# A change to a kernel

A Trainium2 kernel in raw Bass. Each change is traced through the code before it is run; then its result is given, and at the end why.

## The inputs

From the reference program:

~~~python
D_MODEL = 1024
BATCH = 1
SEQ = 512
DEPTH = 2
EPS = 1e-6
HEAD_DIM = 64
BRANCH_W = 512
N_BRANCH = 4
HG_HEADS = 8
HG_DK = 64
HG_DV = 64
HG_CHUNK = 64
MLA_HEADS = 8
MLA_Q_RANK = 256
MLA_KV_RANK = 128
MLA_NOPE = 64
MLA_ROPE = 32
MLA_V = 64
ROPE_BASE = 10000.0
MAX_POS_OFFSET = 4096
DIFF_HEADS = 4
DIFF_QK = 64
DIFF_V = 128
SWA_Q_HEADS = 8
SWA_KV_HEADS = 2
SWA_WINDOW = 128
Q_BLOCK = 128
N_EXPERTS = 16
N_GROUPS = 4
TOP_K = 2
D_FF_EXPERT = 256
IN_SPLITS = (
    HG_HEADS * HG_DK, HG_HEADS * HG_DK, HG_HEADS * HG_DV, HG_HEADS * HG_DV,
    MLA_Q_RANK, MLA_KV_RANK, MLA_ROPE,
    DIFF_HEADS * 2 * DIFF_QK, DIFF_HEADS * 2 * DIFF_QK, DIFF_HEADS * DIFF_V,
    SWA_Q_HEADS * HEAD_DIM, SWA_KV_HEADS * HEAD_DIM, SWA_KV_HEADS * HEAD_DIM,
    N_BRANCH * D_MODEL,
)
N_IN = sum(IN_SPLITS)
SPLIT_POINTS = tuple(sum(IN_SPLITS[:i + 1]) for i in range(len(IN_SPLITS) - 1))
kernel_name = 'hybrid_gated_hgrn2_mla_diff_swa_moe'
~~~

The reference program's inputs, by name, type and shape:

~~~text
x: float32 [1, 512, 1024]
c: float32 [1, 1024]
positions: int32 [1, 512]
ada_w: float32 [2, 1024, 6144]
ada_b: float32 [2, 6144]
norm_mix: float32 [2, 1024]
norm_ffn: float32 [2, 1024]
w_in: float32 [2, 1024, 8864]
hg_lb_logits: float32 [2, 512]
hg_onorm: float32 [2, 64]
mla_q_norm: float32 [2, 256]
mla_kv_norm: float32 [2, 128]
mla_w_uq: float32 [2, 256, 768]
mla_w_ukv: float32 [2, 128, 1024]
mla_qk_norm: float32 [2, 2, 96]
diff_qk_norm: float32 [2, 2, 64]
diff_lam: float32 [2, 4, 64]
diff_onorm: float32 [2, 128]
swa_qk_norm: float32 [2, 2, 64]
swa_sinks: float32 [2, 8]
w_branch: float32 [2, 4, 512, 1024]
w_out: float32 [2, 1024, 1024]
router_w: float32 [1024, 16]
router_bias: float32 [16]
moe_w_gate: float32 [2, 16, 1024, 256]
moe_w_up: float32 [2, 16, 1024, 256]
moe_w_down: float32 [2, 16, 256, 1024]
~~~

## The kernel

This version passes the check below. Parts that the changes do not touch are left out, as marked.

~~~python
import math
from contextlib import ExitStack, contextmanager
import numpy as np
import concourse.bass as bass
from concourse import mybir
from concourse.alu_op_type import AluOpType as ALU
F32, F32R, I32 = mybir.dt.float32, mybir.dt.float32r, mybir.dt.int32
ACT = mybir.ActivationFunctionType
AX = mybir.AxisListType.X
P = 128
D, S, DEPTH = 1024, 512, 2
NT, NC = S // P, D // P
EPS = 1e-6
HEADS, HD = 8, 64
QR, KVR, NOPE, ROPE = 256, 128, 64, 32
# ... lines 16 to 18 left out
BW, NB = 512, 4
NE, NG, FF = 16, 4, 256
PER = NE // NG
SLOT = 2048
RING = 4
GATES = 32
# ... lines 25 to 43 left out
ROW_AT = {}
# ... lines 45 to 49 left out
class Program:
    def __init__(self, eng, name, rate):
        self.eng, self.name, self.rate = eng, name, rate
        self.count, self.frames = {}, []
    def value(self, kind, sem, less=0):
        key = kind, sem.name
        v, fixed = None, self.count.get(key, 0) + (sem.name.rstrip("0123456789") in PRIMED) - less
        path = ()
        for loop, i, before in self.frames:
# ... lines 59 to 67 left out
    def mark(self, sem, n=1):
        key = "seen", sem.name
        self.count[key] = self.count.get(key, 0) + n
    def next(self, sem, n=1):
        self.mark(sem, n)
        return self.value("seen", sem)
    def so_far(self, sem):
        return self.value("seen", sem)
    def gives(self, sem, n=1):
        key = "sent", sem.name
        self.count[key] = self.count.get(key, 0) + n
        return n
    def given(self, sem, less=0):
        return self.value("sent", sem, less)
    @contextmanager
    def loop(self, name, n):
# ... lines 84 to 89 left out
        for key, c in done.items():
            self.rate[self.name, path, key] = c
            self.count[key] = self.count.get(key, 0) + c * n
class Sweep:
# ... lines 94 to 97 left out
    def head(self, n):
        h = n % self.per_tile
        return (h % 2) * 4 + h // 2 if self.kind == "swa" else h
# ... lines 101 to 104 left out
    def banks(self, n):
        return (6, 7) if self.kind == "diff" else (6 + n % 2,)
    def blocks(self, n):
        t = self.tile(n)
# ... lines 109 to 121 stand in the diff
    return [("ada", 4 * s + u + i) for i in range(2)]
RING_ORDER = ([("ada", n) for n in range(8)] + [(c, u) for c in ("hf", "hq", "hi", "hg") for u in range(2)]
# ... lines 124 to 132 stand in the diff
    n, j = divmod(l * len(RING_ORDER) + RING_ORDER.index(key), RING)
    return j, n
def split_place(l, key):
# ... lines 136 to 139 left out
AFTER = {("c", 0): ("c", 2), ("hg_y", 0): ("c", 3), ("up", 0): ("c", 4), ("turn", 0): ("c", 5), ("turn", 2): ("gate", 5),
         ("d", 0): ("d", 2), ("d", 1): ("gate", 7), ("d", 2): ("gate", 8)}
AFTER_UNIT = {"mla": {6: ("gate", 6), 18: ("d", 0)},
              "diff": {4: ("gate", 9), 7: ("gate", 10), 10: ("gate", 11), 13: ("gate", 12)},
              "swa": {1: ("gate", 13), 9: ("gate", 14), 17: ("gate", 15)}}
AFTER_SWEEP = {"mla": ("d", 1)}
LOW_AFTER = dict(AFTER)
LOW_AFTER["up", 1], LOW_AFTER["up", 3] = LOW_AFTER.pop(("turn", 0)), LOW_AFTER.pop(("turn", 2))
# ... lines 148 to 156 left out
def strewn(lag):
    units = NT * (LEVELS + 1)
    at = {}
    for i, key in enumerate([("gate", 1), ("gate", 2), ("gate", 3), ("gate", 4), ("c", 0), ("c", 1)]):
# ... lines 161 to 164 left out
def build(nc, a, out, rate):
    with ExitStack() as ctx:
# ... lines 167 to 172 left out
        ring = sb("ring", RING, SLOT)
        WH = sb("WH", 2, SLOT)
        X = sb("X", NC, S)
# ... lines 176 to 178 left out
        TM = sb("TM", NT, 1024)
        CM = sb("CM", NT, 416)
        DQK = sb("DQK", NT, 1024)
# ... lines 182 to 215 left out
        done = sb("done", 4)
# ... lines 217 to 240 left out
        spare = sb("spare", D)
        ps = ctx.enter_context(nc.psum_tensor("ps", [P, 8, 512], F32))
        def signal(name):
            return ctx.enter_context(nc.semaphore(name))
        def signals(name, n=2):
            return [signal(f"{name}{i}") for i in range(n)]
        filled, emptied, handed = (signals(n, 8) for n in ("filled", "emptied", "handed"))
        slot_loaded, slot_used = (signals(n, RING) for n in ("slot_loaded", "slot_used"))
# ... lines 249 to 252 left out
        expert_loaded, over_loaded = signals("expert_loaded", SLOTS), signals("over_loaded", AHEAD)
        (rows_gathered, rows_used, turned, turn_copied, gate_up_done, hidden_ready, down_done,
         y_ready, y_stored, mixed, mixed_turned) = (signals(n) for n in (
# ... lines 256 to 268 stand in the diff
         h_copied, h_stored,
# ... lines 270 to 276 stand in the diff
             "normed", "gained", "rowmax_ready", "probs_ready", "x_ready",
             "h_copied", "h_stored", "routed", "expert_used", "silu_ready", "hidden_turned",
             "hidden_copied", "first_scaled", "mixed_used", "scaled", "summed", "act_high", "act_ready"))
        waited = signal("waited")
        h_dram = nc.dram_tensor("h_rows", (S, D), F32).ap()
        gate_dram = nc.dram_tensor("gate_logits", (GATES // 4, P, 4, S), F32).ap()
        x_dram = nc.dram_tensor("x_cols", (P, NC * S), F32).ap()
        y_dram = nc.dram_tensor("y_rows", (2 * S, D), F32).ap()
        block = ctx.enter_context(nc.Block())
        def row(name, lo=0, n=None):
            at, w = ROW_AT[name]
            return rows[:, at + lo:at + lo + (w if n is None else n)]
# ... lines 289 to 294 left out
        def heads(ap, n):
            return ap.rearrange("p (h d) -> p h d", h=n)
        def flat(ap):
            return ap.rearrange("p a b -> p (a b)")
# ... lines 299 to 322 left out
        swa_sq = flat(TM8[:, 5:7])[:, 0:640]
        sc = flat(SC[:, :, :])
        rt, rg = heads(sc[:, 3 * S:3 * S + 6 * NT * NE], 6), heads(sc[:, 3 * S + 6 * NT * NE:3 * S + 6 * NT * (NE + NG)], 6)
        ang, angk = SC[:, 1, 0:NT * HALF].rearrange("p (t h) -> p t h", t=NT), SC[:, 2, 0:2 * NT * HALF].rearrange(
            "p (a t h) -> p a t h", a=2, t=NT)
        y_tok = {"mla": Y[:, 3], "diff": flat(DQK[:, 0:2]).rearrange("p (t s) -> p t s", t=NT),
                 "swa": flat(DQK[:, 2:4]).rearrange("p (t s) -> p t s", t=NT)}
        probs = [[SC[:, 2 * i + j] for j in range(2)] for i in range(2)]
        probsT = [heads(SC[:, 4 + i], NT) for i in range(2)]
# ... lines 332 to 335 left out
        low = [rounded("ring", j * SLOT, SLOT) for j in range(RING)]
        Hc, Mc = ([x[:, k] for k in range(NC)] for x in (H, M3))
        M_r = chunks(rounded("M16", 0, NC * S))
        gates_out = {"hgrn": [sqkv[:, i * S:(i + 1) * S] for i in range(2)]}
# ... lines 340 to 345 stand in the diff
        w_ukv = [flat(Y[:, 1])[:, 1536:2048], SC[:, 5]]
        experts = ([flat(Y[:, b]) for b in range(NB)] + [ring[:, j] for j in range(RING)]
                   + [flat(x[:, 2 * i:2 * i + 2]) for x in (TM, DQK) for i in range(2)])
        h_tok = [sqkv[:, t * D:(t + 1) * D] for t in range(3)] + [flat(DVt[:, :, :])[:, 0:D]]
        rows_in = [M16[:, i * D:(i + 1) * D] for i in range(2)]
        rows_T = [heads(M16[:, (2 + i) * D:(3 + i) * D], NC) for i in range(2)]
        onehot = heads(sc[:, 0:2 * S], 2 * NT)
        where = [heads(sc[:, 2 * S + i * 2 * NT * BLOCKS:2 * S + (i + 1) * 2 * NT * BLOCKS], 2 * NT)
                 for i in range(2)]
        place_of, whole = heads(sc[:, 5 * S:5 * S + 2 * NT * NE], 2), heads(sc[:, 5 * S + 128:5 * S + 320], 3)
# ... lines 356 to 359 left out
        hidden_T = heads(sc[:, 4 * S:4 * S + FF], 2)
        y_rows = flat(CM[:, :, :])[:, 0:D], spare[:, 0:D]
        y_two = [heads(flat(Y[:, t]), 2) for t in range(NT)]
        acc = spare[:, 0:D], sc[:, 4 * S:]
# ... lines 364 to 367 left out
        def norm_of(step, t):
            if step == "hg_norm":
                return hgO[:, t], SC[:, 0], HEADS, HD
            if step == "c_norm":
                w, at = ((QR, 0), (KVR, QR))[t]
# ... lines 373 to 381 left out
        def _(eng):
            p = Program(eng, "sp", rate)
            def alone():
                eng.sem_inc(waited, 1)
            xd = a["x"].rearrange("b (t p) d -> p (b t) d", p=P)
            for t in range(NT):
                eng.dma_start(xin[:, t], xd[:, t]).then_inc(inputs_loaded, p.gives(inputs_loaded, 16))
            eng.dma_start(rw[:, :, :], a["router_w"].rearrange("(k p) e -> p k e", p=P)).then_inc(
                inputs_loaded, p.gives(inputs_loaded, 16))
            due = {}
            def gate_store(n):
                kind = max((k for k in FIRST_GATE if FIRST_GATE[k] <= n), key=FIRST_GATE.get)
                eng.wait_ge(gates_copied, p.next(gates_copied))
                alone()
                eng.dma_start(gate_dram[n // 4, :, n % 4], gates_out[kind][n % 2]).then_inc(
                    gates_stored[n % 2], p.gives(gates_stored[n % 2], 16))
            def load(key, parts):
                j, n = ring_place(l, key)
                for c in due.pop(n * RING + j - RING, ()):
                    gate_store(c)
                eng.wait_ge(slot_used[j], n + 1)
                alone()
                for dst, src in parts(j):
                    eng.dma_start(dst, src).then_inc(slot_loaded[j], p.gives(slot_loaded[j], 16))
            def layer(name, i):
                ap = a[name][bass.ds(i, 1)]
                return ap.rearrange("a b c -> (a b) c") if len(ap.shape) == 3 else ap
            def cols(w, c0, n):
                def parts(j):
                    src = w.rearrange("(k p) n -> p k n", p=P)
                    dst = ring[:, j, 0:NC * n].rearrange("p (k n) -> p k n", k=NC)
                    for h in range(4):
                        yield dst[:, 2 * h:2 * h + 2], src[:, 2 * h:2 * h + 2, bass.ds(c0, n)]
                return parts
            for l in range(DEPTH):
                eng.wait_ge(params_used, p.so_far(params_used))
                p.mark(params_used)
                for name, w in ROWS:
                    src = a[name][bass.ds(l, 1)]
                    if len(src.shape) == 3:
                        src = src.rearrange("a b c -> a (b c)")
                    eng.dma_start(row(name), src.partition_broadcast(P).rearrange("p a w -> p (a w)")).then_inc(
                        params_loaded, p.gives(params_loaded, 16))
                for lo, name, n in ((0, "ada_b", 48), (48, "norm_mix", NC), (56, "norm_ffn", NC)):
                    eng.dma_start(pcols[lo:lo + n, :],
                                         a[name][bass.ds(l, 1)].rearrange("a (k p) -> (a k) p", p=P)).then_inc(
                        params_loaded, p.gives(params_loaded, 16))
                w_in = layer("w_in", l)
                def branch(q):
                    def parts(j):
                        src = a["w_branch"][bass.ds(l, 1), q % NB].rearrange("a (k p) n -> p (a k) n", p=P)
# ... lines 433 to 438 stand in the diff
                    if key == ("c", 2):
                        eng.wait_ge(stage_done, p.next(stage_done))
# ... lines 441 to 471 stand in the diff
                        if kind == "gate":
                            j, n = ring_place(l, key)
                            due[n * RING + j] = (2 * i, 2 * i + 1)
                        load(key, cols(w_in, COL[FIRST[kind]] + i * 256, KVR + ROPE if kind == "ckv" else 256))
                p.mark(gates_used, 2)
                def expert(b, m):
                    s = (3 * b + m) % SLOTS
                    name = ("moe_w_gate", "moe_w_up", "moe_w_down")[m]
                    w = a[name].rearrange("l e (p k) n -> l e p (k n)", p=P)[bass.ds(l, 1), b]
                    eng.dma_start(experts[s], w.rearrange("a p x -> (a p) x")).then_inc(
                        expert_loaded[s], p.gives(expert_loaded[s], 16))
                eng.wait_ge(stage_done, p.next(stage_done))
                alone()
                for n in (*range(NB), *range(NB + RING, SLOTS)):
                    expert(n // 3, n % 3)
                for n in range(NB, NB + RING):
                    j = n - NB
                    eng.wait_ge(slot_used[j], len(range(j, (l + 1) * len(RING_ORDER), RING)) + 1)
                    alone()
# ... lines 491 to 510 left out
        def _(eng):
            p = Program(eng, "pe", rate)
            for sem in (*slot_used, *sq_used, *qk_used, *attn_used, *tile_used, *split_used):
                eng.sem_inc(sem, 1)
            def alone():
                eng.sem_inc(waited, 1)
            owed = []
            def later(sem):
                owed.append(sem)
# ... lines 520 to 522 left out
            def mm(o, lhsT, rhs, start=True, stop=True, last=False, transpose=False):
# ... lines 524 to 527 left out
                if owed and not last:
                    ins.then_inc(owed[0], p.gives(owed.pop(0)))
                return ins
            def turn(o, src, k=P, last=False):
# ... lines 532 to 535 left out
            def slot(key):
                j, n = ring_place(l, key)
                eng.wait_ge(slot_loaded[j], 64 * (n + 1))
# ... lines 539 to 557 left out
            def tokens(key, n=256, banks=(0, 2, 1, 3), order=range(NT)):
# ... lines 559 to 566 left out
                for sem in used:
                    later(sem)
            def features(key, banks, ready=None):
# ... lines 570 to 572 left out
                for n in range(2 * NC):
                    m, k = divmod(n, NC) if ready is None else (n % 2, n // 2)
                    if ready is not None and m == 0:
                        eng.wait_ge(h_ready, ready[k])
# ... lines 577 to 581 left out
                for sem in used:
                    later(sem)
            def gates(kind, n, units):
# ... lines 585 to 590 left out
                for at in range(lo, hi):
# ... lines 592 to 599 left out
                    if k == NC - 1:
                        ins.then_inc(gates_done, p.gives(gates_done))
                        if c % 2:
                            for sem in used:
                                later(sem)
            eng.wait_ge(constants_ready, p.next(constants_ready))
            eng.wait_ge(inputs_loaded, p.next(inputs_loaded, 80))
# ... lines 607 to 640 left out
            held = {}
# ... lines 642 to 683 left out
            def chunk_outputs(pr):
# ... lines 685 to 689 left out
                for c in range(NT):
# ... lines 691 to 693 left out
                    for h in range(2):
                        last = c == 3 and h == 1
                        ins = mm(o[:, h * HD:(h + 1) * HD], attnT[pr % 2][h][:, c], TM[:, c, pr * P + h * HD:pr * P + (h + 1) * HD], c == 0, c == 0 or h == 1, last=last)
                        if last:
                            ins.then_inc(filled[b], p.gives(filled[b]))
                            p.mark(emptied[b])
# ... lines 700 to 706 stand in the diff
                        last = k == 1
                        ins = mm(bank(f, 384), cT[:, k, tt(t)], w_uq[:, k, f * 384:(f + 1) * 384], k == 0, k == 1, last=last)
                        if last:
# ... lines 710 to 716 left out
            def mla_turn(t):
                qk = heads(qk_tile[t % 2], 2 * HEADS)
# ... lines 719 to 786 left out
            def section(b, s=0):
                free(b)
                eng.wait_ge(summed, p.next(summed))
# ... lines 790 to 795 left out
            def do(step, i):
# ... lines 797 to 828 left out
                elif step == "swa_turn":
                    eng.wait_ge(gained, p.next(gained, 4))
                    for t in range(NT):
# ... lines 832 to 839 left out
                        turn(ps[:, 3, 0:P], SQKV[:, t, 512:640], last=True).then_inc(
# ... lines 841 to 851 left out
            for l in range(DEPTH):
                free(0)
                eng.wait_ge(params_loaded, p.next(params_loaded, 48 + 16 * len(ROWS)))
                alone()
                turn(ps[:, 0, 0:NCOLP], pcols[0:NCOLP, :], k=NCOLP, last=True).then_inc(
# ... lines 857 to 860 left out
                for s in range(2):
                    section(1, s)
                ready = [p.next(h_ready) for _ in range(NC)]
# ... lines 864 to 876 left out
                    chunk_outputs(pr)
                later(stage_done)
                eng.wait_ge(gates_copied, p.next(gates_copied))
# ... lines 880 to 885 stand in the diff
                for g in range(2):
                    for br in range(NB):
                        wb, used = slot(("branch", g * NB + br))
                        wb = heads(wb, 4)
                        for j in range(4):
                            m = MERGE_BANKS[((g * NB + br) * 4 + j) % 3]
# ... lines 892 to 896 left out
                        later(used)
                        if g * NB + br in (3, 6):
                            section(4)
                ready = fresh()
                later(stage_done)
                for u in range(4):
                    *w, used = weights(("out", u))
# ... lines 904 to 910 left out
                    for sem in used:
                        later(sem)
# ... lines 913 to 915 left out
                for k in range(NC):
                    eng.wait_ge(h_ready, p.next(h_ready))
# ... lines 918 to 1063 left out
        def _(eng):
            p = Program(eng, "act", rate)
            def split_high(key, parts=None):
                j, n = ring_place(l, key)
                i, m = split_place(l, key)
                size, at = split_size(key), 0
                if parts is None or parts == 0:
                    eng.wait_ge(slot_loaded[j], 64 * (n + 1))
                    eng.wait_ge(split_used[i], m + 1)
                if parts is not None:
                    size, at = SLOT // 4, SLOT // 4 * parts
                act(high[i][:, at:at + size], ring[:, j, at:at + size], ACT.Copy).then_inc(
                    high_ready[i], p.gives(high_ready[i], 4 if parts is None else 1))
            def acts_high(src, dst, after=None):
                for x, y in zip(src, dst):
                    if after is not None:
                        eng.wait_ge(after, p.next(after))
                    act(y, x, ACT.Copy).then_inc(act_high, p.gives(act_high))
            for b in (2, 3, 6, 7):
                eng.sem_inc(emptied[b], 1)
                eng.sem_inc(handed[b], 1)
# ... lines 1085 to 1101 stand in the diff
            eng.wait_ge(scalar_step, p.given(scalar_step))
            act(lbw[:, 1], lbw[:, 1], ACT.Ln, bias=consts[:, 1:2]).then_inc(tables_ready, p.gives(tables_ready))
            eng.wait_ge(setup_ready, p.next(setup_ready))
# ... lines 1105 to 1117 left out
            def feature_norm(ready=False):
                for c in range(NC):
# ... lines 1120 to 1126 left out
                    act(SC[:, i], X[:, c], ACT.Square).then_inc(sq_ready[i], p.gives(sq_ready[i]))
                eng.wait_ge(filled[2], p.next(filled[2]))
                act(SC[:, 2], bank(2), ACT.Ln, scale=1.0 / D, bias=consts[:, 0:1]).then_inc(
# ... lines 1130 to 1132 left out
            def shift(at, to, sem):
                for c in range(NC):
                    eng.wait_ge(scaled, p.next(scaled))
                    act(to[c], H[:, c], ACT.Identity, bias=mod[:, at + c:at + c + 1]).then_inc(sem, p.gives(sem))
# ... lines 1137 to 1181 left out
            def do(step_, i):
# ... lines 1183 to 1208 left out
                elif step_ == "up":
# ... lines 1210 to 1212 left out
                    for f in range(2):
# ... lines 1214 to 1218 left out
                        act(heads(mlaV[:, i, f * 256:(f + 1) * 256], 4), kv[:, :, NOPE:], ACT.Copy).then_inc(
# ... lines 1220 to 1245 left out
            for l in range(DEPTH):
                exp_and_ln()
                eng.wait_ge(x_ready, p.so_far(x_ready))
                eng.dma_start(x_dram, flat(X[:, :, :])).then_inc(x_spilled, p.gives(x_spilled, 16))
                feature_norm()
                eng.wait_ge(lamsum_ready, p.next(lamsum_ready))
                act(lams[:, 2:4], lams[:, 0:2], ACT.Exp).then_inc(lamexp_ready, p.gives(lamexp_ready))
                for u in range(2):
                    split_high(("hf", u))
                eng.wait_ge(x_spilled, p.given(x_spilled))
                shift(0, H_hi, h_high)
                for u in range(2):
                    split_high(("hq", u))
                L, fb, kf = flat(hgO), flat(hgB), flat(hgK)
                eng.wait_ge(decay_step, p.next(decay_step))
                act(L, fb, ACT.Abs).then_inc(scalar_step, p.gives(scalar_step))
                eng.wait_ge(scalar_step, p.given(scalar_step))
                act(L, L, ACT.Exp, scale=-1.0).then_inc(scalar_step, p.gives(scalar_step))
                eng.wait_ge(scalar_step, p.given(scalar_step))
                act(L, L, ACT.Ln, bias=consts[:, 1:2]).then_inc(log_ready, p.gives(log_ready))
                eng.wait_ge(decay_step, p.next(decay_step))
                act(kf, kf, ACT.Exp).then_inc(k_ready, p.gives(k_ready))
                split_high(("hi", 0))
                eng.wait_ge(decay_step, p.next(decay_step))
# ... lines 1270 to 1273 left out
                act(L, L, ACT.Ln, bias=consts[:, 1:2]).then_inc(log_ready, p.gives(log_ready))
# ... lines 1275 to 1282 left out
                for u in range(2):
                    for t in range(NT):
                        b = 2 + t % 2
                        eng.wait_ge(filled[b], p.next(filled[b]))
                        act(TM[:, t, 512 + u * 256:512 + (u + 1) * 256], bank(b, 256), ACT.Silu).then_inc(
# ... lines 1288 to 1334 left out
                for g in range(2):
                    for br in range(NB):
                        q = g * NB + br
                        eng.wait_ge(gates_loaded[q % 2], p.next(gates_loaded[q % 2], 16))
                        act(gates_in[q % 2], gates_in[q % 2], ACT.Sigmoid).then_inc(gates_ready, p.gives(gates_ready))
# ... lines 1340 to 1357 left out
                eng.wait_ge(h_ready, p.given(h_ready))
# ... lines 1359 to 1400 left out
            for t in range(NT):
                eng.wait_ge(handed[1], p.next(handed[1]))
                eng.dma_start(out.rearrange("b (t p) d -> p (b t) d", p=P)[:, t], xin[:, t]).then_inc(
                    out_stored, p.gives(out_stored, 16))
            eng.wait_ge(out_stored, p.given(out_stored))
        @block.vector
        def _(eng):
            p = Program(eng, "dve", rate)
            def acts_low(src, dst, hi):
# ... lines 1410 to 1439 stand in the diff
                    emptied[b], p.gives(emptied[b]))
            for b in (0, 1, 4, 5):
                eng.sem_inc(emptied[b], 1)
                eng.sem_inc(handed[b], 1)
            for sem in (params_used, x_ready):
                eng.sem_inc(sem, 1)
# ... lines 1446 to 1452 stand in the diff
            eng.wait_ge(vector_step, p.given(vector_step))
            v.scalar_tensor_tensor(out=lbw[:, 1], in0=lbw[:, 0], scalar=-1.0, in1=lbw[:, 0],
                                          op0=ALU.mult, op1=ALU.max).then_inc(
# ... lines 1456 to 1503 left out
            for c in range(NC):
                eng.wait_ge(filled[c % 2], p.next(filled[c % 2]))
                v.tensor_copy(X[:, c], bank(c % 2)).then_inc(
                    (handed if c == NC - 1 else emptied)[c % 2], p.gives((handed if c == NC - 1 else emptied)[c % 2]))
            def feature_norm(scale_at, norm_at, low=False):
# ... lines 1509 to 1512 left out
                for c in range(NC):
                    v.scalar_tensor_tensor(out=H[:, c], in0=X[:, c], scalar=gain[:, c:c + 1], in1=SC[:, 2],
                                           op0=ALU.mult, op1=ALU.mult).then_inc(scaled, p.gives(scaled))
                    if low and c:
                        h_low(c - 1)
                if low:
                    h_low(NC - 1)
            def h_low(c):
                eng.wait_ge(h_high, p.next(h_high))
                v.scalar_tensor_tensor(out=H_lo[c], in0=H[:, c], scalar=mod[:, c:c + 1], in1=H_hi[c].bitcast(F32),
                                       op0=ALU.add, op1=ALU.subtract).then_inc(h_ready, p.gives(h_ready))
            def head_norm(x, tmp, n, d):
                x = x if len(x.shape) == 3 else heads(x, n)
                eng.wait_ge(squares_ready, p.next(squares_ready))
                tmp = tmp if len(tmp.shape) == 3 else heads(tmp, n)
# ... lines 1528 to 1536 left out
            def rowmax(s, n):
                t, h, w = s.tile(n), s.head(n), len(s.blocks(n)) * P
                bs = s.banks(n)
                for i, b in enumerate(bs):
                    eng.wait_ge(filled[b], p.next(filled[b]))
                    if s.kind == "swa":
# ... lines 1543 to 1574 left out
            def tile_out(s, t):
# ... lines 1576 to 1590 left out
                v.tensor_tensor(heads(dst, HEADS), bank3(b, HEADS, HD), spread(lrec[:, :], HD), ALU.mult).then_inc(
# ... lines 1592 to 1633 left out
            for l in range(DEPTH):
# ... lines 1635 to 1637 left out
                eng.wait_ge(params_loaded, p.next(params_loaded, 48 + 16 * len(ROWS)))
# ... lines 1639 to 1662 left out
                eng.wait_ge(lamexp_ready, p.next(lamexp_ready))
# ... lines 1664 to 1681 left out
                v.tensor_scalar(flat(hgK), flat(fb), -1.0, 0.0, ALU.mult, ALU.min).then_inc(
                    decay_step, p.gives(decay_step))
                eng.wait_ge(log_ready, p.next(log_ready))
# ... lines 1685 to 1692 left out
                v.tensor_tensor(flat(fb), flat(fb), flat(hgO), ALU.subtract).then_inc(
# ... lines 1694 to 1698 left out
                v.memset(flat(DQK[:, 0:2]), 0.0).then_inc(vector_step, p.gives(vector_step))
                v.memset(DQK[:, 3], 0.0).then_inc(vector_step, p.gives(vector_step))
                eng.wait_ge(log_ready, p.next(log_ready))
# ... lines 1702 to 1790 left out
                held = None
                for g in range(2):
                    for br in range(NB):
                        q = g * NB + br
                        eng.wait_ge(gates_ready, p.next(gates_ready))
                        for j in range(4):
# ... lines 1797 to 1799 left out
                            gate = gates_in[q % 2][:, j * S:(j + 1) * S]
# ... lines 1801 to 1803 left out
                            else:
                                eng.wait_ge(added[j % 2], p.so_far(added[j % 2]))
                                p.mark(added[j % 2])
# ... lines 1807 to 1816 stand in the diff
                        v.memset(done[:, 2:3], 0.0).then_inc(gates_used, p.gives(gates_used))
                        if q == 0:
                            v.memset(done[:, 3:4], 0.0).then_inc(params_used, p.gives(params_used))
                        if q in (3, 6):
                            section(4, (3 + q // 3) * NC)
# ... lines 1822 to 1824 left out
                eng.wait_ge(x_back, p.next(x_back, 16))
                for c in range(NC):
                    i = c % 2
                    eng.wait_ge(filled[i], p.next(filled[i]))
                    v.scalar_tensor_tensor(out=X[:, c], in0=bank(i), scalar=mod[:, 2 * NC + c:2 * NC + c + 1],
                                                     in1=X[:, c], op0=ALU.mult, op1=ALU.add).then_inc(
# ... lines 1831 to 1997 left out
        def _(eng):
            p = Program(eng, "pool", rate)
            def split_low(key, parts=None):
                j = ring_place(l, key)[0]
                i, m = split_place(l, key)
                size, at = split_size(key), 0
                if parts is not None:
                    size, at = SLOT // 4, SLOT // 4 * parts
                eng.wait_ge(high_ready[i], 4 * m + (4 if parts is None else parts + 1))
# ... lines 2007 to 2012 left out
            def alone():
                eng.sem_inc(waited, 1)
# ... lines 2015 to 2032 left out
            for lv in range(LEVELS):
                h = 1 << lv
                n = P // (2 * h)
                up = lmask[:, lv].rearrange("p (n a h) -> p n a h", n=n, a=2)[:, :, 1]
                eng.memset(up, 1.0).then_inc(pool_step, p.gives(pool_step))
# ... lines 2038 to 2092 left out
            def do(step_, i):
                if step_ == "hg_norm":
                    for t in range(NT):
                        o = hgO[:, t]
                        gains([(heads(o, HEADS), repeat(row("hg_onorm"), HEADS))],
                              lambda: eng.tensor_tensor(o, o, TM[:, t, 512:1024], ALU.mult).then_inc(
# ... lines 2099 to 2126 left out
            for l in range(DEPTH):
                p.mark(handed[2])
                eng.wait_ge(rows_ready, p.next(rows_ready))
# ... lines 2130 to 2232 left out
    for _ in range(2):
# ... lines 2234 to 2237 left out
~~~

## The check

Each version is built for the chip and then run in the instruction-level simulator with its race detector on. The run must end, and the outputs must be finite and agree with the reference within bounds. A version can fail by a data race, a semaphore race, a deadlock, NaN or inf, wrong values, a read of memory that it has not written, or a refusal by the build. The simulator fills memory that was never written with NaN and refuses most reads of bytes that still belong to an earlier tile.

## Change 1, to the kernel above

~~~diff
--- before.py
+++ after.py
@@ -109,13 +109,13 @@
         return list(range(max(t - 1, 0) if self.kind == "swa" else 0, t + 1))
 MLA, DIFF, SWA = Sweep("mla", HEADS), Sweep("diff", DH), Sweep("swa", HEADS)
 SCHEDULE = [("hg_norm", 0), ("c", 0), ("ada", 0), ("c", 1), ("hg_y", 0), ("c_norm", 0), ("ada", 1), ("c", 2),
-            ("section", 2), ("c_turn", 0), ("up", 0), ("c", 3), ("up", 1), ("turn", 0), ("c", 4),
-            ("up", 2), ("turn", 1), ("up", 3), ("turn", 2), ("ada", 2), ("c", 5), ("turn", 3),
+            ("c_turn", 0), ("up", 0), ("c", 3), ("up", 1), ("turn", 0), ("c", 4),
+            ("up", 2), ("turn", 1), ("up", 3), ("turn", 2), ("section", 2), ("ada", 2), ("c", 5), ("turn", 3),
             ("sweep", MLA), ("dif_norm", 0), ("d", 0), ("dif_norm", 1), ("ada", 3), ("d", 1), ("dif_norm", 2),
             ("d", 2), ("dif_norm", 3), ("mla_y", 0), ("swa_norm", 0), ("swa_norm", 1),
             ("swa_norm", 2), ("section", 3), ("swa_norm", 3), ("dif_turn", 0), ("swa_turn", 0),
             ("sweep", DIFF), ("dif_post", 0), ("sweep", SWA), ("dif_y", 0), ("swa_y", 0)]
-ADA_IN_MERGE = {0: 0, 1: 2, 3: 0, 4: 2}
+ADA_IN_MERGE = {0: 0, 1: 1, 3: 2, 4: 3}
 def gate_keys(kind):
     return [("gate", FIRST_GATE[kind] // 2 + i) for i in range(GATE_SLOTS[kind])]
 def ada_keys(s, u):
@@ -124,9 +124,8 @@
               + [("cq", 0), ("ckv", 0)] + gate_keys("hgrn")
               + [("c", 0), ("c", 1)] + ada_keys(2, 0) + [("c", 2), ("c", 3)] + ada_keys(2, 2)
               + [("c", 4), ("c", 5)] + ada_keys(3, 0) + gate_keys("mla")
-              + [("d", 0)] + ada_keys(3, 2) + [("d", 1), ("d", 2)] + gate_keys("diff") + gate_keys("swa")
-              + [key for q in range(2 * NB) for key in
-                 [("branch", q)] + (ada_keys(4 + q // 3, ADA_IN_MERGE[q]) if q in ADA_IN_MERGE else [])]
+              + [("d", 0), ("d", 1)] + ada_keys(3, 2) + [("d", 2)] + gate_keys("diff") + gate_keys("swa")
+              + [("branch", q) for q in range(2 * NB)]
               + [("out", u) for u in range(4)])
 SPLITS = [key for key in RING_ORDER if key[0] not in ("ada", "branch")]
 def ring_place(l, key):
@@ -256,13 +255,13 @@
              "rows_gathered", "rows_used", "turned", "turn_copied", "gate_up_done", "hidden_ready",
              "down_done", "y_ready", "y_stored", "mixed", "mixed_turned"))
         y_loaded = signals("y_loaded", NT)
-        (inputs_loaded, setup_loaded, params_loaded, out_stored) = (signal(n) for n in (
-            "inputs_loaded", "setup_loaded", "params_loaded", "out_stored"))
+        (inputs_loaded, setextra_loaded, params_loaded, out_stored) = (signal(n) for n in (
+            "inputs_loaded", "setextra_loaded", "params_loaded", "out_stored"))
         gates_stored, gates_loaded = signals("gates_stored"), signals("gates_loaded")
         vector_step, scalar_step, pool_step = (
             signal(n) for n in ("vector_step", "scalar_step", "pool_step"))
         (constants_ready, setup_ready, tables_ready, gates_done, gates_copied, gates_ready,
-         gates_used, stage_done, x_spilled, x_back, up_loaded,
+         gates_used, stage_done, x_spilled, x_back, extra_loaded,
          params_used, rows_ready, lamsum_ready, lamexp_ready, h_high, h_ready, decay_step, log_ready,
          k_ready, b_ready, qin_ready, edec_ready, squares_ready,
          sums_ready, rms_ready, normed, gained, rowmax_ready, probs_ready, x_ready,
@@ -270,7 +269,7 @@
          routed, expert_used, silu_ready, hidden_turned, hidden_copied, first_scaled, mixed_used,
          scaled, summed, act_high, act_ready) = (signal(n) for n in (
              "constants_ready", "setup_ready", "tables_ready", "gates_done", "gates_copied",
-             "gates_ready", "gates_used", "stage_done", "x_spilled", "x_back", "up_loaded",
+             "gates_ready", "gates_used", "stage_done", "x_spilled", "x_back", "extra_loaded",
              "params_used", "rows_ready", "lamsum_ready", "lamexp_ready", "h_high", "h_ready",
              "decay_step", "log_ready", "k_ready",
              "b_ready", "qin_ready", "edec_ready", "squares_ready", "sums_ready", "rms_ready",
@@ -340,6 +339,7 @@
         gates_out["mla"] = gates_out["diff"] = gates_out["swa"] = [
             flat(CM[:, :, :])[:, i * S:(i + 1) * S] for i in range(2)]
         gates_in = [flat(DVt[:, :, :]), sqkv[:, 0:4 * S]]
+        late_ada = [flat(x[:, 2 * i:2 * i + 2]) for x in (TM, DQK) for i in range(2)]
         act_hi = chunks(rounded("H", 0, NC * S))
         H_hi, H_lo = chunks(rounded("X", 0, NC * S)), act_hi
         w_uq = flat(Y[:, 1])[:, 0:1536].rearrange("p (k n) -> p k n", k=2)
@@ -433,6 +433,15 @@
                         for h in range(4):
                             yield ring[:, j, h * 512:(h + 1) * 512], src[:, h, bass.ds(q // NB * 512, 512)]
                     return parts
+                def gate_load(q):
+                    eng.dma_start(gates_in[q % 2], gate_dram[2 * (q % NB) + q // NB].rearrange("p c s -> p (c s)")).then_inc(
+                        gates_loaded[q % 2], p.gives(gates_loaded[q % 2], 16))
+                def late(i):
+                    for u in range(2):
+                        w = layer("ada_w", l).rearrange("(k p) n -> p k n", p=P)
+                        eng.dma_start(heads(late_ada[i % 2 * 2 + u], NC),
+                                      w[:, :, bass.ds(4 * D + (2 * i + u) * 256, 256)]).then_inc(
+                            extra_loaded, p.gives(extra_loaded, 16))
                 FIRST = dict(hf="hf", hq="hq", hi="hi", hg="hg", cq="cq", ckv="ckv", c="dq", d="sq", gate="gate")
                 for key in RING_ORDER:
                     kind, i = key
@@ -441,31 +450,41 @@
                         alone()
                         uq, ukv = layer("mla_w_uq", l), layer("mla_w_ukv", l)
                         for k in range(2):
-                            eng.dma_start(w_uq[:, k], uq[k * P:(k + 1) * P, :]).then_inc(up_loaded, p.gives(up_loaded, 16))
+                            eng.dma_start(w_uq[:, k], uq[k * P:(k + 1) * P, :]).then_inc(extra_loaded, p.gives(extra_loaded, 16))
                             eng.dma_start(w_ukv[k], ukv[:, k * 512:(k + 1) * 512]).then_inc(
-                                up_loaded, p.gives(up_loaded, 16))
+                                extra_loaded, p.gives(extra_loaded, 16))
                     if kind == "ada":
                         load(key, cols(layer("ada_w", l), i * 256, 256))
                     elif kind == "branch":
+                        if i >= 4:
+                            eng.wait_ge(gates_used, p.next(gates_used))
+                            alone()
+                            gate_load(i - 2)
+                        if i == 4:
+                            eng.wait_ge(x_spilled, p.next(x_spilled, 16))
+                            alone()
+                            eng.dma_start(flat(X[:, :, :]), x_dram).then_inc(x_back, p.gives(x_back, 16))
                         load(key, branch(i))
-                        if i == 0:
-                            for at in sorted(due):
-                                for n in due.pop(at):
-                                    gate_store(n)
+                        if i == 3:
                             for n in range(2):
                                 eng.wait_ge(gates_stored[n], p.given(gates_stored[n]))
                                 alone()
                             eng.wait_ge(stage_done, p.next(stage_done))
                             alone()
-                        elif i >= 2:
+                            gate_load(0)
+                            gate_load(1)
+                            late(0)
+                            eng.wait_ge(stage_done, p.next(stage_done))
+                            alone()
+                            late(1)
+                        if i in (5, 6):
+                            late(i - 3)
+                    elif key == ("out", 0):
+                        for q in (6, 7):
                             eng.wait_ge(gates_used, p.next(gates_used))
                             alone()
-                        eng.dma_start(gates_in[i % 2], gate_dram[2 * (i % NB) + i // NB].rearrange("p c s -> p (c s)")).then_inc(
-                            gates_loaded[i % 2], p.gives(gates_loaded[i % 2], 16))
-                        if i == 2:
-                            eng.wait_ge(x_spilled, p.next(x_spilled, 16))
-                            alone()
-                            eng.dma_start(flat(X[:, :, :]), x_dram).then_inc(x_back, p.gives(x_back, 16))
+                            gate_load(q)
+                        load(key, cols(layer("w_out", l), 0, 256))
                     elif kind == "out":
                         load(key, cols(layer("w_out", l), i * 256, 256))
                     else:
@@ -700,7 +719,8 @@
                 later(attn_used[pr % 2])
             def up(t):
                 if t == 0:
-                    eng.wait_ge(up_loaded, p.next(up_loaded, 64))
+                    eng.wait_ge(extra_loaded, p.next(extra_loaded, 64))
+                    p.mark(extra_loaded, 128)
                 for f in range(2):
                     free(f)
                     for k in range(2):
@@ -880,6 +900,7 @@
                 alone()
                 for step, i in SCHEDULE:
                     do(step, i)
+                later(stage_done)
                 for b in (2, 3):
                     eng.wait_ge(emptied[b], p.so_far(emptied[b]))
                     alone()
@@ -1085,17 +1106,17 @@
             act = nc.scalar.activation
             with nc.allow_non_contiguous_dma(reason="a few hundred parameters, once"):
                 eng.dma_start(cact[:, :], a["c"].rearrange("b (k p) -> p (b k)", p=P)).then_inc(
-                    setup_loaded, p.gives(setup_loaded, 16))
+                    setextra_loaded, p.gives(setextra_loaded, 16))
                 eng.dma_start(posi[:, :], a["positions"].rearrange("b (t p) -> p (b t)", p=P)).then_inc(
-                    setup_loaded, p.gives(setup_loaded, 16))
+                    setextra_loaded, p.gives(setextra_loaded, 16))
                 for i in range(2):
                     eng.dma_start(lbz[:, i], a["hg_lb_logits"][i].rearrange("(c p) -> p c", p=P)).then_inc(
-                        setup_loaded, p.gives(setup_loaded, 16))
+                        setextra_loaded, p.gives(setextra_loaded, 16))
             eng.dma_start(bias_row[:, :], a["router_bias"].rearrange("(a e) -> a e", a=1)
                                  .partition_broadcast(P).rearrange("p a e -> p (a e)")).then_inc(
-                setup_loaded, p.gives(setup_loaded, 16))
+                setextra_loaded, p.gives(setextra_loaded, 16))
             eng.wait_ge(constants_ready, p.next(constants_ready))
-            eng.wait_ge(setup_loaded, p.next(setup_loaded, 80))
+            eng.wait_ge(setextra_loaded, p.next(setextra_loaded, 80))
             act(cact[:, :], cact[:, :], ACT.Silu).then_inc(tables_ready, p.gives(tables_ready))
             eng.wait_ge(setup_ready, p.next(setup_ready))
             act(lbw[:, 1], lbw[:, 1], ACT.Exp, scale=-1.0).then_inc(scalar_step, p.gives(scalar_step))
@@ -1410,30 +1431,39 @@
                 for x, y, h in zip(src, dst, hi):
                     eng.wait_ge(act_high, p.next(act_high))
                     v.tensor_tensor(y, x, h.bitcast(F32), ALU.subtract).then_inc(act_ready, p.gives(act_ready))
-            def ada(section, u, s=0, ks=range(NC)):
+            def ada(section, u, s=0):
                 places = [ring_place(l, key) for key in ada_keys(section, u)]
-                js = [j for j, _ in places]
-                w = [ring[:, j].rearrange("p (k n) -> p k n", k=NC) for j in js]
+                for j, n in places:
+                    eng.wait_ge(slot_loaded[j], 64 * (n + 1))
+                weighed([ring[:, j] for j, _ in places], u, s, range(NC), [slot_used[j] for j, _ in places])
+                if u == 2:
+                    for j, n in places:
+                        eng.wait_ge(slot_used[j], n + 2)
+                    v.tensor_copy(done[:, s:s + 1], acc[s][:, 0:1]).then_inc(summed, p.gives(summed))
+            def ada_late(i, ks):
+                if ks[0] == 0:
+                    if i == 0:
+                        p.mark(extra_loaded, 64)
+                    eng.wait_ge(extra_loaded, p.next(extra_loaded, 32))
+                weighed(late_ada[i % 2 * 2:i % 2 * 2 + 2], i % 2 * 2, 0, ks)
+                if ks[-1] == NC - 1 and i % 2:
+                        eng.wait_ge(vector_step, p.given(vector_step))
+                        v.tensor_copy(done[:, 0:1], acc[0][:, 0:1]).then_inc(summed, p.gives(summed))
+            def weighed(src, u, s, ks, used=None):
+                w = [heads(x, NC) for x in src]
                 part = [acc[s][:, (u + i) * 256:(u + i + 1) * 256] for i in range(2)]
-                if ks[0] == 0:
-                    for j, n in places:
-                        eng.wait_ge(slot_loaded[j], 64 * (n + 1))
                 for k in ks:
                     for i in range(2):
                         if k:
-                            eng.wait_ge(vector_step, p.given(vector_step, less=1 if k < NC - 1 else 1 - i))
+                            eng.wait_ge(vector_step, p.given(vector_step, less=1 if used is None or k < NC - 1 else 1 - i))
                             ins = v.scalar_tensor_tensor(out=part[i], in0=w[i][:, k], scalar=cact[:, k:k + 1],
                                                          in1=part[i], op0=ALU.mult, op1=ALU.add)
                         else:
                             ins = v.tensor_scalar(part[i], w[i][:, 0], cact[:, 0:1], None, ALU.mult)
-                        if k < NC - 1:
+                        if used is None or k < NC - 1:
                             ins.then_inc(vector_step, p.gives(vector_step))
                         else:
-                            ins.then_inc(slot_used[js[i]], 1)
-                if u == 2 and ks[-1] == NC - 1:
-                    for j, n in places:
-                        eng.wait_ge(slot_used[j], n + 2)
-                    v.tensor_copy(done[:, s:s + 1], part[0][:, 0:1]).then_inc(summed, p.gives(summed))
+                            ins.then_inc(used[i], 1)
             def section(b, s):
                 eng.wait_ge(filled[b], p.next(filled[b]))
                 v.tensor_tensor(mod[:, bass.ds(s, NC)], bank(b, NC), colT[:, bass.ds(s, NC)], ALU.add).then_inc(
@@ -1446,7 +1476,7 @@
             def alone():
                 eng.sem_inc(waited, 1)
             v = nc.vector
-            eng.wait_ge(setup_loaded, p.next(setup_loaded, 80))
+            eng.wait_ge(setextra_loaded, p.next(setextra_loaded, 80))
             eng.wait_ge(constants_ready, p.next(constants_ready))
             v.tensor_tensor(lbw[:, 0], lbz[:, 0], lbz[:, 1], ALU.subtract).then_inc(
                 vector_step, p.gives(vector_step))
@@ -1807,10 +1837,10 @@
                                 v.tensor_tensor(SC[:, j], bank(i), gate, ALU.mult).then_inc(
                                     handed[i], p.gives(handed[i]))
                             if held is not None:
-                                ada(*held, 0, range(2 * j, 2 * j + 2))
+                                ada_late(held, range(2 * j, 2 * j + 2))
                         held = None
                         if q in ADA_IN_MERGE:
-                            held = 4 + q // 3, ADA_IN_MERGE[q]
+                            held = ADA_IN_MERGE[q]
                         for i in MERGE_BANKS:
                             sem = handed[i] if br else emptied[i]
                             eng.wait_ge(sem, p.given(sem))
~~~

### Trace

1. The hunks, in order.
   - `SCHEDULE`: `("section", 2)` moves to just before `("ada", 2)`. `ADA_IN_MERGE` becomes `{0: 0, 1: 1, 3: 2, 4: 3}`.
   - `RING_ORDER`: `("d", 1)` goes ahead of `ada_keys(3, 2)`, and the merge's ada keys leave the ring.
   - Semaphores: `up_loaded` becomes `extra_loaded`, and `setup_loaded` becomes `setextra_loaded`.
   - `late_ada`: four 2048-element views, two on TM and two on DQK.
   - SP: `gate_load` and `late`, with the gate loads, X return and waits moved to branches 3 to 7 and `("out", 0)`.
   - PE: `up` marks 128 more of `extra_loaded`, and a `later(stage_done)` follows the schedule.
   - ACT: rename only.
   - DVE: `ada` is split into `ada`, `ada_late` and `weighed`. The merge calls `ada_late(held, ...)`.

2. Renames. `setextra_loaded` gets 16 for cact, 16 for posi, 2×16 for lbz and 16 for bias_row, which is 80. ACT and DVE both wait with `p.next(setextra_loaded, 80)`, and the name is in both tuples at the same position. This closes.

3. `("section", 2)` later. `ada_keys(2, 2)` is consumed at `("ada", 1)`, ahead of both the old and new place. `("ada", 2)`, which restarts accumulation for section 3, still follows the section on DVE, and DVE's `section` begins with `eng.wait_ge(filled[b], ...)`. The sum is therefore read before it is overwritten.

4. Ring stores. Is any gate store lost now that the drain `for at in sorted(due)` is gone? `due` is keyed by the global index `n * RING + j`, and `load` pops that index minus 4. Branches 0, 1, 2 and 3 pop the last four indices ahead of the branches, so every entry has gone by the end of `load(key, branch(3))`. The `gates_stored` waits and `gate_load(0)` follow it. No store is missed.

5. `gates_used`. SP waits once at each of branches 4, 5, 6, 7 and twice at `("out", 0)`: six waits, plus `p.mark(gates_used, 2)`, equals DVE's eight memsets. At branch 4, count 1 (q=0 finished) admits gate 2 into `gates_in[0]`. At branch 7, count 4 admits gate 5. At out 0, counts 5 and 6 admit gates 6 and 7. Each load follows the use of its own buffer.

6. `stage_done`. SP formerly waited at `("c", 2)`, branch 0 and the experts, three per layer. It now waits four times, with one added PE increment. The second increment's place is in left-out lines. The added one rides on the next eligible matmul, the first of merge q=0, which needs branch 0's slot. SP has loaded branch 0 before stopping at branch 3. No cycle appears. Branch 4 needs branch 0's slot released by q=0 and gates 0 loaded at branch 3, both available.

7. Sums in the merge. After q=0, `held = 0`, and during q=1 the calls are ks (0,1), (2,3), (4,5), (6,7). `held = 1` runs in q=2 and increments `summed`. PE's `section(4)` after q=3 waits for it. Items 2 and 3 run in q=4 and q=5, ahead of the section after q=6. Counts match, and acc[0] restarts in q=4 after DVE's `section` at q=3.

8. Operands of `weighed`. `late_ada` views are F32 SBUF of 2048, reshaped to [P, 8, 256]. Parts are 256 wide at offset `(u + i) * 256` with u = 0 or 2, reaching 1024. The columns `4 * D + (2 * i + u) * 256` run from 4096 to 5888+256 = 6144. That covers the last third, since `ada_b` has 48 rows of 128 = 6144. Shapes are legal.

9. `extra_loaded` totals. The mla_up weights give 4×16 = 64. Each `late(i)` gives 2×16 = 32, four times, which is 128. PE waits 64 and marks 128. DVE marks 64, then waits 96, 128, 160, 192. Totals agree per layer, and layer 2 starts at 192 for everyone. PE's 64 is met before any late DMA is issued, since `late(0)` comes behind a later PE `stage_done`.

10. Does 96 mean that `late(0)` has landed? SP issues, at branch 3:
   - `late(0)`: two DMAs into TM, +16 each on `extra_loaded`;
   - `eng.wait_ge(stage_done, ...)`, raised by the first merge matmul;
   - `late(1)`: two DMAs into DQK, +16 each on the same `extra_loaded`.

   Nothing between them waits on `extra_loaded`. The first merge matmul depends on branch 0 and on the schedule, not on TM's DMAs, so it may already be complete when SP gets there.

11. Four DMAs are then in flight on one semaphore, starting at 64. Suppose the first DMA of `late(0)` has posted 16, its second 8, and the first DMA of `late(1)` 8: the value is 64 + 16 + 8 + 8 = 96. DVE passes `p.next(extra_loaded, 32)` in q=1 and reads `late_ada[1]`, part of which has not arrived. Could same-queue order save it? The Trainium skill's DMA page says completion is not FIFO per issuing engine, and says that two DMAs in flight sharing a semaphore can satisfy the first one's threshold early. It asks for one semaphore per in-flight slot. This does not close: increments of different DMAs can meet the wait for 96.

12. Does DVE's progress keep `late(1)` back? `late(1)` needs only `stage_done`; the DVE wait of 96 stands in q=1, after q=0's products. SP's next gate, `gates_used` at branch 4, comes after `late(1)` is issued. So the overlap is the ordinary order here.

13. Later pairs. `late(2)` is issued at branch 5 once `gates_used` reaches 2, that is, after q=1. DVE's wait for 128 sits in q=2, so `late(2)` can be in flight while 128 is still awaited for `late(1)`. `late(3)` is issued after q=2 has finished, and the wait for 160 comes in q=4. `late(2)` has no completion wait before `late(3)`. The same fault recurs for 128 and 160; only 192 is safe, being the full total.

14. Reuse of TM by `late(2)`. The last two reads of `ada_late(0)`, at k=7, increment `vector_step`, but for even i no wait on that precedes q=1's `gates_used` memset; only the banks' semaphores are waited for. VectorE's queue is strict FIFO by the skill, and whether that suffices for the detector is not shown. This is a second, weaker point. For `late(3)`, `i % 2` brings `eng.wait_ge(vector_step, p.given(vector_step))` and the copy, which closes it.

15. TM and DQK occupancy at `late(0)` and `late(1)`: DQK holds `y_tok` for diff and swa, read by the final schedule steps on PE, and the added `stage_done` comes after those. TM's last readers lie partly in left-out lines, with no printed conflict. X's return moved to branch 4 is still waited for through `x_back`.

16. Weighing. Ring, gate and stage counts balance and no deadlock is found. The standing fault is `extra_loaded`, shared by `late` loads in flight together while DVE waits for intermediate totals. It follows from the issue order itself and would be flagged as a wait that different increments can meet. The stale read it permits, and TM's reuse, rank behind it. The forecast is a semaphore race.

Verdict before the run: it fails with a semaphore race (chance of passing: 22 in 100).

### Result

The version failed with a semaphore race.

~~~text
SemaphoreRace: DVE (I-19039) waits for semaphore $221 extra_loaded >= 96, which can be met by SP (I-520) (incremented it to 80), SP (I-521) (incremented it to 96) and also by SP (I-524) (incremented it to 112), SP (I-525) (incremented it to 128): on hardware the wait may pass after either.
~~~

## Why change 1 failed

Another version passed the same check. Against the failing version (the hunks that bear on the fault; 4 others are left out):

~~~diff
--- before.py
+++ after.py
@@ -255,22 +255,22 @@
              "rows_gathered", "rows_used", "turned", "turn_copied", "gate_up_done", "hidden_ready",
              "down_done", "y_ready", "y_stored", "mixed", "mixed_turned"))
         y_loaded = signals("y_loaded", NT)
-        (inputs_loaded, setextra_loaded, params_loaded, out_stored) = (signal(n) for n in (
-            "inputs_loaded", "setextra_loaded", "params_loaded", "out_stored"))
+        (inputs_loaded, seteven_loaded, params_loaded, out_stored) = (signal(n) for n in (
+            "inputs_loaded", "seteven_loaded", "params_loaded", "out_stored"))
         gates_stored, gates_loaded = signals("gates_stored"), signals("gates_loaded")
         vector_step, scalar_step, pool_step = (
             signal(n) for n in ("vector_step", "scalar_step", "pool_step"))
         (constants_ready, setup_ready, tables_ready, gates_done, gates_copied, gates_ready,
-         gates_used, stage_done, x_spilled, x_back, extra_loaded,
-         params_used, rows_ready, lamsum_ready, lamexp_ready, h_high, h_ready, decay_step, log_ready,
+         gates_used, stage_done, x_spilled, x_back, even_loaded, odd_loaded,
+         params_used, rows_ready, lamsum_ready, lamexp_ready, h_ready, decay_step, log_ready,
          k_ready, b_ready, qin_ready, edec_ready, squares_ready,
          sums_ready, rms_ready, normed, gained, rowmax_ready, probs_ready, x_ready,
          h_copied, h_stored,
          routed, expert_used, silu_ready, hidden_turned, hidden_copied, first_scaled, mixed_used,
          scaled, summed, act_high, act_ready) = (signal(n) for n in (
              "constants_ready", "setup_ready", "tables_ready", "gates_done", "gates_copied",
-             "gates_ready", "gates_used", "stage_done", "x_spilled", "x_back", "extra_loaded",
-             "params_used", "rows_ready", "lamsum_ready", "lamexp_ready", "h_high", "h_ready",
+             "gates_ready", "gates_used", "stage_done", "x_spilled", "x_back", "even_loaded", "odd_loaded",
+             "params_used", "rows_ready", "lamsum_ready", "lamexp_ready", "h_ready",
              "decay_step", "log_ready", "k_ready",
              "b_ready", "qin_ready", "edec_ready", "squares_ready", "sums_ready", "rms_ready",
              "normed", "gained", "rowmax_ready", "probs_ready", "x_ready",
@@ -441,7 +441,7 @@
                         w = layer("ada_w", l).rearrange("(k p) n -> p k n", p=P)
                         eng.dma_start(heads(late_ada[i % 2 * 2 + u], NC),
                                       w[:, :, bass.ds(4 * D + (2 * i + u) * 256, 256)]).then_inc(
-                            extra_loaded, p.gives(extra_loaded, 16))
+                            (even_loaded, odd_loaded)[i % 2], p.gives((even_loaded, odd_loaded)[i % 2], 16))
                 FIRST = dict(hf="hf", hq="hq", hi="hi", hg="hg", cq="cq", ckv="ckv", c="dq", d="sq", gate="gate")
                 for key in RING_ORDER:
                     kind, i = key
@@ -450,9 +450,9 @@
                         alone()
                         uq, ukv = layer("mla_w_uq", l), layer("mla_w_ukv", l)
                         for k in range(2):
-                            eng.dma_start(w_uq[:, k], uq[k * P:(k + 1) * P, :]).then_inc(extra_loaded, p.gives(extra_loaded, 16))
+                            eng.dma_start(w_uq[:, k], uq[k * P:(k + 1) * P, :]).then_inc(even_loaded, p.gives(even_loaded, 16))
                             eng.dma_start(w_ukv[k], ukv[:, k * 512:(k + 1) * 512]).then_inc(
-                                extra_loaded, p.gives(extra_loaded, 16))
+                                even_loaded, p.gives(even_loaded, 16))
                     if kind == "ada":
                         load(key, cols(layer("ada_w", l), i * 256, 256))
                     elif kind == "branch":
@@ -719,8 +719,8 @@
                 later(attn_used[pr % 2])
             def up(t):
                 if t == 0:
-                    eng.wait_ge(extra_loaded, p.next(extra_loaded, 64))
-                    p.mark(extra_loaded, 128)
+                    eng.wait_ge(even_loaded, p.next(even_loaded, 64))
+                    p.mark(even_loaded, 64)
                 for f in range(2):
                     free(f)
                     for k in range(2):
@@ -1443,8 +1443,8 @@
             def ada_late(i, ks):
                 if ks[0] == 0:
                     if i == 0:
-                        p.mark(extra_loaded, 64)
-                    eng.wait_ge(extra_loaded, p.next(extra_loaded, 32))
+                        p.mark(even_loaded, 64)
+                    eng.wait_ge((even_loaded, odd_loaded)[i % 2], p.next((even_loaded, odd_loaded)[i % 2], 32))
                 weighed(late_ada[i % 2 * 2:i % 2 * 2 + 2], i % 2 * 2, 0, ks)
                 if ks[-1] == NC - 1 and i % 2:
                         eng.wait_ge(vector_step, p.given(vector_step))
~~~

The message reports `extra_loaded >= 96`, and the code gives that number. The `mla_w_uq` and `mla_w_ukv` loads raise the semaphore to 64, and `late(0)` adds two DMAs of 16 (80, 96). SP then waits only on `stage_done` and issues `late(1)`, two more DMAs on the same semaphore (112, 128). DVE's `p.next(extra_loaded, 32)` for item 0 comes in q=1, and nothing holds `late(1)` back until that wait has passed or until the increments of `late(0)` have arrived. Increments from either pair can therefore make up 96.

The message shows this for the wait for 96, and the Trainium skill's DMA page states the mechanism too: two DMAs in flight on one semaphore can satisfy the first one's threshold early; its advice is one semaphore per in-flight slot.

The repair puts even items on `even_loaded` and odd ones on `odd_loaded`. `late(2)` is issued after the second `gates_used`, hence after DVE's wait for item 0, and `late(3)` after the third, hence after the wait for item 1. This cures the order and does more than silence the check. With the one semaphore, DVE on a chip could read `late_ada` before the data has landed, by that page; not run.

In the kernel before the change these `ada_w` weights went through ring slots, each with its own `slot_loaded[j]`.

The trace in hindsight. The forecast was right. Steps 10 to 12 decided it, and the message's 80, 96, 112 and 128 are the four increments of 16 that step 10 lists, counted from 64. Step 13's further overlaps, at 128 and 160, follow from the same code but were not reported; the repair's alternation removes them. Step 14's doubt, the k=7 reads of TM before `late(2)`, stands unchanged in the version that passes, so the check does not object to it; for a chip that settles nothing. Step 6 rested on left-out lines for the place of one `stage_done` increment, and step 15 for TM's last readers; the passing version keeps both.

To carry over. When several DMA loads move onto one completion semaphore, check for each intermediate threshold whether the next load can be issued both before the consumer has passed its wait and before the loads which that wait counts have completed; if it can, put the next load on another semaphore, hold it back until one of the two has happened, or let the consumer wait for the full total.
